# Reordering of the layer-1 mixer's tail schedule string (`TAIL`)

A Trainium2 kernel in Tile, reviewed for correctness before it was run.

## The reference

~~~python
import jax, jax.numpy as jnp
from jax import lax
import numpy as np
D_MODEL = 1024
BATCH = 1
SEQ = 256
DEPTH = 2
D_FF = 2816
EPS = 1e-6
NSA_HEADS = 8
NSA_KV_GROUPS = 2
HEAD_DIM = 64
NSA_WIDTH = NSA_HEADS * HEAD_DIM
KV_WIDTH = NSA_KV_GROUPS * HEAD_DIM
CMP_BLOCK = 32
CMP_STRIDE = 16
CMP_HIDDEN = 128
SLC_BLOCK = 64
RATIO = SLC_BLOCK // CMP_STRIDE
SLC_TOP_N = 16
WINDOW = 512
Q_BLOCK = 128
FORCE_BONUS = 1e4
CONV_WIDTH = 512
CONV_K = 3
IN_SIZES = (NSA_WIDTH, 3 * NSA_HEADS, KV_WIDTH, KV_WIDTH, KV_WIDTH, KV_WIDTH,
            KV_WIDTH, KV_WIDTH, CONV_WIDTH, CONV_WIDTH, CONV_WIDTH)
IN_COLS = sum(IN_SIZES)
IN_SPLITS = tuple(int(s) for s in np.cumsum(IN_SIZES)[:-1])
MIX_OUT = NSA_WIDTH + CONV_WIDTH
RWKV_HEAD = 64
RWKV_HEADS = D_MODEL // RWKV_HEAD
DECAY_LORA = 64
AAA_LORA = 64
GATE_LORA = 128
LNX_EPS = 64e-5
kernel_name = "hybrid_nsa_shortconv_rwkv7_macaron"
def rmsnorm(x, g):
    xf = x.astype(jnp.float32)
    y = xf * lax.rsqrt(jnp.mean(xf * xf, -1, keepdims=True) + EPS)
    return (y * g.astype(jnp.float32)).astype(x.dtype)
def macaron_half_ffn(x, pre_g, post_g, w_gate, w_up, w_down):
    h = rmsnorm(x, pre_g)
    h = (jax.nn.silu(h @ w_gate) * (h @ w_up)) @ w_down
    return x + 0.5 * rmsnorm(h, post_g)
def alibi_slopes(n):
    return 2.0 ** (-8.0 * jnp.arange(1, n + 1, dtype=jnp.float32) / n)
def masked_softmax(s, mask):
    s = jnp.where(mask, s.astype(jnp.float32), -jnp.inf)
    m = jnp.max(s, -1, keepdims=True)
    m = jnp.where(jnp.isfinite(m), m, 0.0)
    p = jnp.exp(s - m)
    return p / jnp.maximum(jnp.sum(p, -1, keepdims=True), 1e-30)
def compress_blocks(kv, pe, w1, w2):
    B, S, G, Dh = kv.shape
    halves = kv.reshape(B, S // CMP_STRIDE, CMP_STRIDE, G, Dh)
    blocks = jnp.concatenate([halves[:, :-1], halves[:, 1:]], axis=2)
    blocks = blocks + pe[None, None, :, None, :]
    nc = blocks.shape[1]
    flat = blocks.transpose(0, 1, 3, 2, 4).reshape(B, nc, G, CMP_BLOCK * Dh)
    return jax.nn.gelu(flat @ w1) @ w2
def nsa_attention(q, gates, kc, vc, k_slc, v_slc, k_win, v_win):
    B, S, H, Dh = q.shape
    G = kc.shape[2]
    R = H // G
    n_cmp = kc.shape[1]
    n_slc = S // SLC_BLOCK
    top_n = min(SLC_TOP_N, n_slc)
    slopes = alibi_slopes(H).reshape(G, R)
    cmp_end = jnp.arange(n_cmp) * CMP_STRIDE + (CMP_BLOCK - 1)
    qg = q.reshape(B, S, G, R, Dh) * (Dh ** -0.5)
    gg = gates.reshape(B, S, G, R, 3)
    kb = k_slc.reshape(B, n_slc, SLC_BLOCK, G, Dh).transpose(0, 3, 1, 2, 4)
    vb = v_slc.reshape(B, n_slc, SLC_BLOCK, G, Dh).transpose(0, 3, 1, 2, 4)
    gather = jax.vmap(jax.vmap(lambda blocks, ix: blocks[ix]))
    kw = jnp.pad(k_win, ((0, 0), (WINDOW, 0), (0, 0), (0, 0)))
    vw = jnp.pad(v_win, ((0, 0), (WINDOW, 0), (0, 0), (0, 0)))
    j = jnp.arange(n_slc)
    offs = jnp.arange(SLC_BLOCK)
    woffs = jnp.arange(Q_BLOCK + WINDOW) - WINDOW
    def query_block(qi):
        q0 = qi * Q_BLOCK
        t = q0 + jnp.arange(Q_BLOCK)
        qb = lax.dynamic_slice_in_dim(qg, q0, Q_BLOCK, axis=1)
        gb = lax.dynamic_slice_in_dim(gg, q0, Q_BLOCK, axis=1)
        d_cmp = t[:, None] - cmp_end[None, :]
        s = jnp.einsum("btgrd,bngd->bgrtn", qb, kc) - slopes[:, :, None, None] * d_cmp
        p_cmp = masked_softmax(s, d_cmp >= 0)
        o_cmp = jnp.einsum("bgrtn,bngd->btgrd", p_cmp.astype(vc.dtype), vc)
        imp = jnp.pad(p_cmp.sum(2), ((0, 0), (0, 0), (0, 0), (0, 1)))
        imp = imp.reshape(B, G, Q_BLOCK, n_slc, RATIO)
        last = imp[..., RATIO - 1]
        prev = jnp.pad(last, ((0, 0), (0, 0), (0, 0), (1, 0)))[..., :-1]
        imp = imp.sum(-1) - 0.5 * last + 0.5 * prev
        blk_t = (t // SLC_BLOCK)[:, None]
        forced = (j == 0) | (j == blk_t) | (j == blk_t - 1)
        imp = jnp.where(forced, imp + FORCE_BONUS, imp)
        imp = jnp.where(j <= blk_t, imp, -jnp.inf)
        _, idx = lax.top_k(imp, top_n)
        ks = gather(kb, idx)
        vs = gather(vb, idx)
        d_slc = t[:, None, None] - (idx[..., None] * SLC_BLOCK + offs)
        s = jnp.einsum("btgrd,bgtnld->bgrtnl", qb, ks) - slopes[:, :, None, None, None] * d_slc[:, :, None]
        mask = jnp.broadcast_to((d_slc >= 0)[:, :, None], s.shape)
        p = masked_softmax(s.reshape(B, G, R, Q_BLOCK, -1), mask.reshape(B, G, R, Q_BLOCK, -1))
        o_slc = jnp.einsum("bgrtm,bgtmd->btgrd", p.astype(vs.dtype),
                           vs.reshape(B, G, Q_BLOCK, top_n * SLC_BLOCK, Dh))
        kwb = lax.dynamic_slice_in_dim(kw, q0, Q_BLOCK + WINDOW, axis=1)
        vwb = lax.dynamic_slice_in_dim(vw, q0, Q_BLOCK + WINDOW, axis=1)
        kpos = q0 + woffs
        d_win = t[:, None] - kpos[None, :]
        mask = (d_win >= 0) & (d_win < WINDOW) & (kpos[None, :] >= 0)
        s = jnp.einsum("btgrd,bsgd->bgrts", qb, kwb) - slopes[:, :, None, None] * d_win
        p = masked_softmax(s, mask)
        o_win = jnp.einsum("bgrts,bsgd->btgrd", p.astype(vwb.dtype), vwb)
        return gb[..., 0:1] * o_cmp + gb[..., 1:2] * o_slc + gb[..., 2:3] * o_win
    out = lax.map(query_block, jnp.arange(S // Q_BLOCK))
    return out.transpose(1, 0, 2, 3, 4, 5).reshape(B, S, H * Dh)
def short_conv(b_gate, c_gate, u, conv_w, conv_b):
    z = c_gate * u
    y = lax.conv_general_dilated(z, conv_w[:, None, :].astype(z.dtype), window_strides=(1,),
                                 padding=[(CONV_K - 1, 0)],
                                 dimension_numbers=("NWC", "WIO", "NWC"),
                                 feature_group_count=z.shape[-1])
    return b_gate * (y + conv_b)
def nsa_shortconv_mixer(h, w_in, cmp_pe_k, cmp_w1_k, cmp_w2_k, cmp_pe_v, cmp_w1_v, cmp_w2_v,
                        conv_w, conv_b, w_out):
    B, S, _ = h.shape
    q, g, kc, vc, ks, vs, kw, vw, cb, cc, cu = jnp.split(h @ w_in, IN_SPLITS, axis=-1)
    kv = lambda t: t.reshape(B, S, NSA_KV_GROUPS, HEAD_DIM)
    kc = compress_blocks(kv(kc), cmp_pe_k, cmp_w1_k, cmp_w2_k)
    vc = compress_blocks(kv(vc), cmp_pe_v, cmp_w1_v, cmp_w2_v)
    o_nsa = nsa_attention(q.reshape(B, S, NSA_HEADS, HEAD_DIM),
                          jax.nn.sigmoid(g).reshape(B, S, NSA_HEADS, 3),
                          kc, vc, kv(ks), kv(vs), kv(kw), kv(vw))
    o_conv = short_conv(cb, cc, cu, conv_w, conv_b)
    return jnp.concatenate([o_nsa.astype(h.dtype), o_conv], axis=-1) @ w_out
def rwkv7_mixer(h, mu, w_r, w_k, w_v, w_o, w0, w_dec1, w_dec2, a0, w_a1, w_a2,
                w_g1, w_g2, k_k, k_a, r_k, lnx_g, lnx_b):
    B, S, D = h.shape
    H, N = RWKV_HEADS, RWKV_HEAD
    xx = jnp.pad(h, ((0, 0), (1, 0), (0, 0)))[:, :-1] - h
    xr, xw, xk, xv, xa, xg = [h + xx * mu[i] for i in range(6)]
    r = xr @ w_r
    k = xk @ w_k
    v = xv @ w_v
    w_log = -jax.nn.softplus(-(w0 + jnp.tanh(xw @ w_dec1) @ w_dec2)) - 0.5
    a = jax.nn.sigmoid(a0 + (xa @ w_a1) @ w_a2)
    g = jax.nn.sigmoid(xg @ w_g1) @ w_g2
    kk = (k * k_k).reshape(B, S, H, N).astype(jnp.float32)
    kk = kk * lax.rsqrt(jnp.maximum(jnp.sum(kk * kk, -1, keepdims=True), 1e-12))
    k = k * (1.0 + (a - 1.0) * k_a)
    decay = jnp.exp(-jnp.exp(w_log.astype(jnp.float32)))
    heads = lambda t: t.reshape(B, S, H, N).astype(jnp.float32).transpose(1, 0, 2, 3)
    xs = (heads(r), heads(decay), heads(k), heads(v), kk.transpose(1, 0, 2, 3), heads(a))
    def step(state, inp):
        r_t, w_t, k_t, v_t, kk_t, a_t = inp
        sa = jnp.einsum("bhij,bhj->bhi", state, -kk_t)
        state = (state * w_t[:, :, None, :] + sa[..., None] * (kk_t * a_t)[:, :, None, :]
                 + v_t[..., None] * k_t[:, :, None, :])
        return state, jnp.einsum("bhij,bhj->bhi", state, r_t)
    state0 = jnp.zeros((B, H, N, N), jnp.float32)
    _, y = lax.scan(step, state0, xs)
    y = y.transpose(1, 0, 2, 3)
    mean = jnp.mean(y, -1, keepdims=True)
    var = jnp.mean(jnp.square(y - mean), -1, keepdims=True)
    y = ((y - mean) * lax.rsqrt(var + LNX_EPS)).reshape(B, S, D) * lnx_g + lnx_b
    rh, kh, vh = (t.reshape(B, S, H, N).astype(jnp.float32) for t in (r, k, v))
    bonus = (jnp.sum(rh * kh * r_k, -1, keepdims=True) * vh).reshape(B, S, D)
    return ((y + bonus).astype(h.dtype) * g) @ w_o
def setup_inputs(seed: int = 0) -> dict:
    key = jax.random.key(seed)
    keys = iter(jax.random.split(key, 80))
    def nrm(shape, scale):
        return jax.random.normal(next(keys), shape, jnp.float32) * scale
    def unif(shape, lo, hi):
        return jax.random.uniform(next(keys), shape, jnp.float32, lo, hi)
    def gain(n=D_MODEL):
        return 1.0 + nrm((n,), 0.05)
    inp = {"x": nrm((BATCH, SEQ, D_MODEL), 1.0)}
    def add_ffn(p):
        inp[p + "_pre_g"] = gain()
        inp[p + "_post_g"] = gain()
        inp[p + "_w_gate"] = nrm((D_MODEL, D_FF), D_MODEL ** -0.5)
        inp[p + "_w_up"] = nrm((D_MODEL, D_FF), D_MODEL ** -0.5)
        inp[p + "_w_down"] = nrm((D_FF, D_MODEL), D_FF ** -0.5)
    add_ffn("l0_ffn1")
    inp["l0_mix_pre_g"] = gain()
    inp["l0_mix_post_g"] = gain()
    inp["l0_w_in"] = nrm((D_MODEL, IN_COLS), D_MODEL ** -0.5)
    for kvn in ("k", "v"):
        inp["l0_cmp_pe_" + kvn] = nrm((CMP_BLOCK, HEAD_DIM), 0.1)
        inp["l0_cmp_w1_" + kvn] = nrm((CMP_BLOCK * HEAD_DIM, CMP_HIDDEN), (CMP_BLOCK * HEAD_DIM) ** -0.5)
        inp["l0_cmp_w2_" + kvn] = nrm((CMP_HIDDEN, HEAD_DIM), CMP_HIDDEN ** -0.5)
    inp["l0_conv_w"] = nrm((CONV_K, CONV_WIDTH), 0.5)
    inp["l0_conv_b"] = nrm((CONV_WIDTH,), 0.02)
    inp["l0_w_out"] = nrm((MIX_OUT, D_MODEL), MIX_OUT ** -0.5)
    add_ffn("l0_ffn2")
    add_ffn("l1_ffn1")
    inp["l1_mix_pre_g"] = gain()
    inp["l1_mix_post_g"] = gain()
    inp["l1_mu"] = unif((6, D_MODEL), 0.0, 1.0)
    inp["l1_w_r"] = nrm((D_MODEL, D_MODEL), D_MODEL ** -0.5)
    inp["l1_w_k"] = nrm((D_MODEL, D_MODEL), D_MODEL ** -0.5)
    inp["l1_w_v"] = nrm((D_MODEL, D_MODEL), D_MODEL ** -0.5)
    inp["l1_w_o"] = nrm((D_MODEL, D_MODEL), D_MODEL ** -0.5)
    inp["l1_w0"] = unif((D_MODEL,), -6.0, 1.0)
    inp["l1_w_dec1"] = nrm((D_MODEL, DECAY_LORA), D_MODEL ** -0.5)
    inp["l1_w_dec2"] = nrm((DECAY_LORA, D_MODEL), 0.1 * DECAY_LORA ** -0.5)
    inp["l1_a0"] = nrm((D_MODEL,), 0.5)
    inp["l1_w_a1"] = nrm((D_MODEL, AAA_LORA), D_MODEL ** -0.5)
    inp["l1_w_a2"] = nrm((AAA_LORA, D_MODEL), 0.5 * AAA_LORA ** -0.5)
    inp["l1_w_g1"] = nrm((D_MODEL, GATE_LORA), D_MODEL ** -0.5)
    inp["l1_w_g2"] = nrm((GATE_LORA, D_MODEL), GATE_LORA ** -0.5)
    inp["l1_k_k"] = 0.85 + nrm((D_MODEL,), 0.05)
    inp["l1_k_a"] = 1.0 + nrm((D_MODEL,), 0.05)
    inp["l1_r_k"] = nrm((RWKV_HEADS, RWKV_HEAD), 0.1)
    inp["l1_lnx_g"] = gain()
    inp["l1_lnx_b"] = nrm((D_MODEL,), 0.02)
    add_ffn("l1_ffn2")
    return inp
def reference(x,
              l0_ffn1_pre_g, l0_ffn1_post_g, l0_ffn1_w_gate, l0_ffn1_w_up, l0_ffn1_w_down,
              l0_mix_pre_g, l0_mix_post_g, l0_w_in,
              l0_cmp_pe_k, l0_cmp_w1_k, l0_cmp_w2_k, l0_cmp_pe_v, l0_cmp_w1_v, l0_cmp_w2_v,
              l0_conv_w, l0_conv_b, l0_w_out,
              l0_ffn2_pre_g, l0_ffn2_post_g, l0_ffn2_w_gate, l0_ffn2_w_up, l0_ffn2_w_down,
              l1_ffn1_pre_g, l1_ffn1_post_g, l1_ffn1_w_gate, l1_ffn1_w_up, l1_ffn1_w_down,
              l1_mix_pre_g, l1_mix_post_g, l1_mu, l1_w_r, l1_w_k, l1_w_v, l1_w_o,
              l1_w0, l1_w_dec1, l1_w_dec2, l1_a0, l1_w_a1, l1_w_a2, l1_w_g1, l1_w_g2,
              l1_k_k, l1_k_a, l1_r_k, l1_lnx_g, l1_lnx_b,
              l1_ffn2_pre_g, l1_ffn2_post_g, l1_ffn2_w_gate, l1_ffn2_w_up, l1_ffn2_w_down):
    layers = [
        dict(ffn1=(l0_ffn1_pre_g, l0_ffn1_post_g, l0_ffn1_w_gate, l0_ffn1_w_up, l0_ffn1_w_down),
             norms=(l0_mix_pre_g, l0_mix_post_g),
             mixer=nsa_shortconv_mixer,
             mix=(l0_w_in, l0_cmp_pe_k, l0_cmp_w1_k, l0_cmp_w2_k, l0_cmp_pe_v, l0_cmp_w1_v,
                  l0_cmp_w2_v, l0_conv_w, l0_conv_b, l0_w_out),
             ffn2=(l0_ffn2_pre_g, l0_ffn2_post_g, l0_ffn2_w_gate, l0_ffn2_w_up, l0_ffn2_w_down)),
        dict(ffn1=(l1_ffn1_pre_g, l1_ffn1_post_g, l1_ffn1_w_gate, l1_ffn1_w_up, l1_ffn1_w_down),
             norms=(l1_mix_pre_g, l1_mix_post_g),
             mixer=rwkv7_mixer,
             mix=(l1_mu, l1_w_r, l1_w_k, l1_w_v, l1_w_o, l1_w0, l1_w_dec1, l1_w_dec2, l1_a0,
                  l1_w_a1, l1_w_a2, l1_w_g1, l1_w_g2, l1_k_k, l1_k_a, l1_r_k, l1_lnx_g, l1_lnx_b),
             ffn2=(l1_ffn2_pre_g, l1_ffn2_post_g, l1_ffn2_w_gate, l1_ffn2_w_up, l1_ffn2_w_down)),
    ]
    for i in range(DEPTH):
        p = layers[i]
        x = macaron_half_ffn(x, *p["ffn1"])
        pre_g, post_g = p["norms"]
        x = x + rmsnorm(p["mixer"](rmsnorm(x, pre_g), *p["mix"]), post_g)
        x = macaron_half_ffn(x, *p["ffn2"])
    return x
_drawn_inputs = setup_inputs
def setup_inputs(seed=0):
    import zlib
    import numpy as np
    out = dict(_drawn_inputs(seed))
    spreads = {}
    factors = {'l0_cmp_pe_k': 8.0,
     'l1_ffn1_post_g': 2.681,
     'l1_w_dec1': 8.0,
     'l1_w_dec2': 8.0,
     'l1_k_k': 2.756,
     'l1_lnx_b': 5.691,
     'l1_ffn2_pre_g': 3.381,
     'l1_ffn2_post_g': 4.571}
    for name, (base, spread) in spreads.items():
        noise = np.random.default_rng([zlib.crc32(name.encode()), seed]).standard_normal(out[name].shape)
        drawn = base * np.exp(spread * noise) if base else spread * noise
        out[name] = __import__('jax').numpy.asarray(drawn.astype(out[name].dtype))
    for name, factor in factors.items():
        out[name] = (out[name] * factor).astype(out[name].dtype)
    return out
~~~

## The kernel before

This version passed the check below.

Parts that the change does not touch are left out, as marked.

~~~python
from contextlib import ExitStack, contextmanager
from math import prod
import concourse.bass as bass
import concourse.tile as tile
from concourse import mybir
from concourse.masks import make_identity
F32 = mybir.dt.float32
F32R = mybir.dt.float32r
AF = mybir.ActivationFunctionType
ALU = mybir.AluOpType
AX = mybir.AxisListType.X
PSUM = bass.MemoryType.PSUM
P = 128
D = 1024
S = 256
KD = D // P
FF = 2816
KF = FF // P
EPS = 1e-6
KAPPA = 0.6065306597126334
def row_bcast(ap, n):
    return bass.AP(tensor=ap.tensor, offset=ap.offset, ap=[[0, P], [1, n]])
class Trunk:
    PIN = 15
    LAST = 4
    LEAD = (0, 4)
    SHQ = 2
    SH0 = 2
    PROJ = "fccfccccfcccmmfcmcfmmffcfcmfmfcmffcfffccmmmmffccc"
    ATT = "ffafaffafaffaaaafffaafffaafaaafaaafaafffaaafafafaffaffafffaafafafaafffaaafaaaafffffaffaafa"
    RE = 1
    VPIN = 5
    HSV = (0, 2, 3, 4, 7)
    HPIN = 1
    PRE = 14
    CA = 6
    CB = 11
    FILL = "vvvz-vvtvvvbvvvhth-vvvvtthvtvtvv-h-vv-h-"
    TAIL = ("vvvgvz0xxvxx0A00gAggsB0eA000aAy1a1y1a1aa1yBy11b1bb2B22b2B2b222ocpocc33cc33p3d/3dooddodqooo"
            "ooooooq")
    WIDE = (1, 3)
    HP = ((1, 0),)
    def __init__(self, tc, A, es):
        self.tc, self.nc, self.A = tc, tc.nc, A
        pool = lambda name, bufs, **kw: es.enter_context(tc.tile_pool(name=name, bufs=bufs, **kw))
        self.const = pool("const", 1)
        self.nlo = 0
        self.lead = None
        self.raws = pool("raws", 4)
        self.up = pool("up", 18)
        self.bp = pool("bp", 8)
        self.xp = pool("xp", 4)
        self.small = pool("small", 1)
        self.gains = pool("gains", 2)
        self.ps_mm = pool("ps_mm", 4, space=PSUM)
        self.ps_fl = pool("ps_fl", 2, space=PSUM)
        self.ps_tr = pool("ps_tr", 2, space=PSUM)
        self.ident = self.const.tile([P, P], F32, name="ident")
        make_identity(self.nc, self.ident)
        self.nhalf = self.const.tile([P, 1], F32, name="nhalf")
        self.nc.vector.memset(self.nhalf, -0.5)
        self.epsc = {}
        for e in (EPS, EPS / (0.5 * 0.5)):
            self.epsc[e] = self.const.tile([P, 1], F32, name="eps")
            self.nc.vector.memset(self.epsc[e], e)
        self.tail_of, self.held, self.later, self.free = {}, [], [], -4
        self.x = [self.const.tile([P, D], F32, name=f"x{m}") for m in range(2)]
    def bank(self):
        return self.ps_mm.tile([P, 512], F32, name="mm")
    def fbank(self):
        return self.ps_fl.tile([P, 512], F32, name="fl")
    def tbank(self):
        return self.ps_tr.tile([P, 512], F32, name="tr")
    def u(self, dt=F32):
        return self.up.tile([P, 1024], dt, name="u")
    def b8(self, dt=F32):
        return self.bp.tile([P, 2048], dt, name="b8")
    def b8k(self, dt=F32):
        return self.b8(dt)[:, :2048].rearrange("p (k s) -> p k s", s=S)
    def xn(self):
        return self.xp.tile([P, 1024], F32, name="xn")
    def sm(self, name, *shape, bufs=1):
        return self.small.tile([P] + list(shape), F32, name=name, bufs=bufs)
    def behind(self, engine):
        traced = self.nc.cur_bb.bb.instructions
        return self.tc.issue_after(next(i for i in reversed(traced) if i.engine == engine))
    @contextmanager
    def pe_after(self, ins):
        traced = self.nc.cur_bb.bb.instructions
        n = len(traced)
        yield
        for i in traced[n:]:
            if i.engine == mybir.EngineType.PE:
                self.tc.add_manual_dep(i, ins.ins.name, mybir.DependencyInfo(
                    mybir.DependencyClass.Sync, mybir.DependencyReason.DATA))
    @contextmanager
    def pe_in_order(self):
        traced = self.nc.cur_bb.bb.instructions
        n = len(traced)
        yield
        prev = None
        for i in traced[n:]:
            if i.engine == mybir.EngineType.PE:
                if prev is not None:
                    self.tc.add_manual_dep(i, prev.name, mybir.DependencyInfo(
                        mybir.DependencyClass.NoSync, mybir.DependencyReason.DATA))
                prev = i
    def paced(self, main, fill):
        for ins in main:
            step = object()
            with self.pe_after(ins) if ins is not None else ExitStack():
                step = next(fill, step)
    def packed(self):
        t = self.small.tile([P, 1296], F32, name="pk")
        used = [0]
        def piece(*shape):
            o, n = used[0], prod(shape)
            used[0] += n
            assert used[0] <= 1296
            ap = t[:, o:o + n]
            return ap if len(shape) == 1 else ap.rearrange({2: "p (a b) -> p a b", 3: "p (a b c) -> p a b c"}[len(shape)],
                                                           **dict(zip("ab", shape)))
        return piece
    def load_x(self, m):
        for sl in self.HALF:
            self.nc.sync.dma_start(self.x[m][:, sl], self.A["x"][0, m * P:(m + 1) * P, sl])
    def store_x(self, m):
        if m < 0:
            return
        for sl in self.HALF:
            self.nc.sync.dma_start(self.A["out"][0, m * P:(m + 1) * P, sl], self.x[m][:, sl])
    def gain_cols(self, name):
        nc = self.nc
        row, col, pt = self.xn()[0:KD, 0:P], self.sm("gcol", KD), self.tbank()
        nc.sync.dma_start(row, self.A[name].rearrange("(k p) -> k p", p=P))
        nc.tensor.transpose(pt[:, :KD], row, self.ident[0:KD, 0:KD])
        nc.vector.tensor_copy(col, pt[:, :KD])
        return col
    def hl_tiles(self):
        return [self.b8(F32R).rearrange("p (k i s) -> p k i s", k=4, i=2) for _ in range(2)]
    def hl(self, t, k, s=slice(0, S)):
        return tuple(t[k // 4][:, k % 4, i, s] for i in range(2))
    def norm_in(self, gname):
        hilo = []
        def start(m, first=False):
            if m < 0:
                hilo.extend([(self.gain_cols if first else self.gain)(gname), *self.hl_tiles()])
                return
            g, *hl = hilo
            if g.shape[1] == KD:
                self.hT_split(self.pre_norm(m), hl, m, g)
            else:
                hi, lo = self.hT_split(self.pre_norm(m, g), hl, m)
                if m == 0:
                    self.held[:2] = hi.ins, lo.ins
                else:
                    self.later = [hi.ins, lo.ins, self.tail_of["pow"]]
        return hilo, start
    def gain(self, name):
        t = self.gains.tile([P, D], F32, name="gain")
        self.nc.sync.dma_start(t, row_bcast(self.A[name], D))
        return t
    def kview(self, name):
        return self.A[name].rearrange("(k p) f -> p k f", p=P)
    def split(self, src, hi, lo):
        i = self.nc.scalar.activation(hi, src, AF.Copy)
        return i, self.nc.vector.tensor_sub(lo, src, hi.bitcast(F32))
    def split_u(self, src):
        self.free -= 1
        behind = self.held if self.free < 0 else []
        if self.free < -4:
            behind = behind + self.later
        with ExitStack() as es:
            for i in behind:
                es.enter_context(self.tc.issue_after(i))
            return self.split_free(src)
    def split_free(self, src):
        n = src.shape[1]
        hi, lo = (self.u(F32R)[:, :n * src.shape[2]].rearrange("p (a b) -> p a b", a=n) for _ in range(2))
        self.nlo += 1
        if n == 1 and src.shape[2] == 512:
            if self.nlo % 3 == 0:
                self.nc.vector.tensor_copy(hi, src)
                self.nc.gpsimd.tensor_sub(lo, src, hi.bitcast(F32))
            else:
                self.split(src, hi, lo)
            return hi, lo
        pool = self.share and self.nlo % self.share == 0 and self.free < -4
        self.nc.scalar.activation(hi, src, AF.Copy)
        ax = 1 if n > 1 else 2
        m = src.shape[ax] // (2 if pool else 1)
        for i in range(0, src.shape[ax], m):
            c = (slice(None),) * ax + (slice(i, i + m),)
            (self.nc.gpsimd if pool else self.nc.vector).tensor_sub(lo[c], src[c], hi[c].bitcast(F32))
        return hi, lo
    def load_w(self, src, nk, pieces, transfers=1):
        raw = self.raws.tile([P, nk, src.shape[2]], F32, name="raw")
        n = nk // transfers
        for i in range(0, nk, n):
            self.nc.sync.dma_start(raw[:, i:i + n, :], src[:, i:i + n, :])
        n = nk // pieces
        out = []
        for i in range(pieces):
            hi, lo = self.split_u(raw[:, i * n:(i + 1) * n, :])
            out += [(hi[:, k, :], lo[:, k, :]) for k in range(n)]
        return out
    def cols(self, src, spans):
        raw = self.raws.tile([P, KD, sum(w for _, w in spans)], F32, name="raw")
        o = 0
        for c, w in spans:
            self.nc.sync.dma_start(raw[:, :, o:o + w], src[:, :, c:c + w])
            o += w
        return raw
    def split_cols(self, raw, c0, n):
        nk = min(KD, 1024 // n)
        out = []
        for k0 in range(0, KD, nk):
            hi, lo = self.split_u(raw[:, k0:k0 + nk, c0:c0 + n])
            out += [(hi[:, k, :], lo[:, k, :]) for k in range(nk)]
        return out
    def mm3(self, out, a, b, start, stop):
        mm = self.nc.tensor.matmul
        mm(out, a[0], b[0], start=start, stop=False)
        mm(out, a[0], b[1], start=False, stop=False)
        mm(out, a[1], b[0], start=False, stop=stop)
    def rstd(self, ss):
        nc = self.nc
        r, r2 = self.sm("rstd", 1, bufs=8), self.sm("rstd2", 1, bufs=8)
        nc.scalar.activation(r, ss[1], AF.Identity, bias=ss[0])
        self.tail_of["pow"] = nc.gpsimd.tensor_tensor(r2, r, self.nhalf, op=ALU.pow).ins
        return r2
    def sum_in(self, ss, sq, src, scale, eps):
        s = self.sm("ss", 1, bufs=8)
        i = self.nc.scalar.activation(sq, src, AF.Square, scale=scale, accum_out=s)
        if not ss:
            e = self.sm("sse", 1, bufs=8)
            self.nc.vector.tensor_scalar(e, s, eps, None, op0=ALU.add)
            s = e
        ss.append(s)
        return i
    HALF = (slice(0, 512), slice(512, 1024))
# ... lines 242 to 405 left out
    def l0_body(self, ht, after):
        nc, A = self.nc, self.A
        self.share = self.SHQ
        V, T, G, SC = nc.vector, nc.tensor, nc.gpsimd, nc.scalar
        ident = self.ident
        H, NB = 8, 32
        BIG = 1e30
# ... lines 413 to 501 left out
        def features():
            raw = self.cols(win, [(536, 256)])
            w = [self.split_cols(raw, i * P, P) for i in range(2)]
            for n in "kv":
                w1[n] = self.raws.tile([P, 16, P], F32, name="raw")
# ... lines 507 to 587 left out
        def attend(m):
            L = (m + 1) * P
# ... lines 590 to 726 left out
    def l1_setup(self, st):
        nc, A = self.nc, self.A
        V, T, G = nc.vector, nc.tensor, nc.gpsimd
# ... lines 730 to 744 left out
        lw1 = self.raws.tile([P, 2, KD, P], F32, name="raw")
# ... lines 746 to 756 left out
    def l1_vraw(self, st, hh, i):
        raw = st["vraw"][hh, i] = self.raws.tile([P, 4, 512], F32, name="raw")
        self.nc.sync.dma_start(raw, self.kview("l1_w_v")[:, i * 4:i * 4 + 4, hh * 512:(hh + 1) * 512])
    def l1_start(self, st, m):
        V, SC = self.nc.vector, self.nc.scalar
# ... lines 762 to 780 left out
    def l1_body(self, st, after):
# ... lines 782 to 784 left out
        V, T, G, SC = nc.vector, nc.tensor, nc.gpsimd, nc.scalar
        ident = self.ident
        NC, CH, C = 8, 4, 64
# ... lines 788 to 803 left out
        sel = self.small.tile([P, NC, 16], F32R, name="sel")
# ... lines 805 to 820 left out
        VT, ZV = [], []
        def values(hh, m):
            if len(VT) == hh:
                VT.append(self.gains.tile([P, 2, 512], F32, name="gain"))
# ... lines 825 to 862 left out
        BK = lambda c: gk[c // 4][:, c % 4]
        KR = lambda c: kr_[c // 4][:, c % 4]
# ... lines 865 to 879 left out
        lw2 = self.raws.tile([P, 2, 1024], F32, name="raw")
# ... lines 881 to 936 left out
        dt = self.gains.tile([P, 1024], F32, name="gain")
        dt4 = dt.rearrange("p (t j h) -> p t j h", j=2, h=16)
        AM = []
# ... lines 940 to 1128 left out
        def affine(m):
            if not lnx:
                lnx.append(self.raws.tile([P, 2, 1024], F32, name="raw"))
# ... lines 1132 to 1146 left out
        YB = {}
# ... lines 1148 to 1266 left out
        def late(g, first=0):
            E = mybir.EngineType
# ... lines 1269 to 1284 left out
        parts |= dict(x=x64(0), y=x64(1), s=late(spread1()), e=late(parts["v"]), p=late(head_out(0)), q=head_out(1),
                      A=late(affine(0)), B=late(affine(1)), o=late(out))
        with self.pe_in_order():
            for p in self.TAIL:
                if p == "/":
                    self.share = 2
# ... lines 1291 to 1309 left out
_INS = ['x', 'l0_ffn1_pre_g', 'l0_ffn1_post_g', 'l0_ffn1_w_gate', 'l0_ffn1_w_up', 'l0_ffn1_w_down', 'l0_mix_pre_g', 'l0_mix_post_g', 'l0_w_in', 'l0_cmp_pe_k', 'l0_cmp_w1_k', 'l0_cmp_w2_k', 'l0_cmp_pe_v', 'l0_cmp_w1_v', 'l0_cmp_w2_v', 'l0_conv_w', 'l0_conv_b', 'l0_w_out', 'l0_ffn2_pre_g', 'l0_ffn2_post_g', 'l0_ffn2_w_gate', 'l0_ffn2_w_up', 'l0_ffn2_w_down', 'l1_ffn1_pre_g', 'l1_ffn1_post_g', 'l1_ffn1_w_gate', 'l1_ffn1_w_up', 'l1_ffn1_w_down', 'l1_mix_pre_g', 'l1_mix_post_g', 'l1_mu', 'l1_w_r', 'l1_w_k', 'l1_w_v', 'l1_w_o', 'l1_w0', 'l1_w_dec1', 'l1_w_dec2', 'l1_a0', 'l1_w_a1', 'l1_w_a2', 'l1_w_g1', 'l1_w_g2', 'l1_k_k', 'l1_k_a', 'l1_r_k', 'l1_lnx_g', 'l1_lnx_b', 'l1_ffn2_pre_g', 'l1_ffn2_post_g', 'l1_ffn2_w_gate', 'l1_ffn2_w_up', 'l1_ffn2_w_down']
_STAGES = [("ffn", "l0_ffn1"), ("l0_mix",), ("ffn", "l0_ffn2"),
           ("ffn", "l1_ffn1"), ("l1_mix",), ("ffn", "l1_ffn2")]
def kernel(**inputs):
# ... lines 1314 to 1318 left out
    for name in _INS:
        a = _np.ascontiguousarray(inputs[name])
        arrays[f"in_{name}_dram"] = a
        aps[name] = nc.dram_tensor(f"in_{name}_dram", a.shape, mybir.dt.from_np(a.dtype), kind="ExternalInput").ap()
    aps["out"] = nc.dram_tensor("out_0_dram", (1, S, D), F32, kind="ExternalOutput").ap()
# ... lines 1324 to 1328 left out
~~~

## The change

The edit changes the order in which the tail of the RWKV mixer interleaves its generators. The first step of `p` (`late(head_out(0))`) moves back, behind two steps of chunk 3, so that the chunk recurrence reaches the tensor engine sooner. The step lists of the other parts are meant to feed the same work in a tighter order. No arithmetic, tile or transfer is rewritten.

~~~diff
--- before.py
+++ after.py
@@ -35,9 +35,9 @@
     PRE = 14
     CA = 6
     CB = 11
     FILL = "vvvz-vvtvvvbvvvhth-vvvvtthvtvtvv-h-vv-h-"
-    TAIL = ("vvvgvz0xxvxx0A00gAggsB0eA000aAy1a1y1a1aa1yBy11b1bb2B22b2B2b222ocpocc33cc33p3d/3dooddodqooo"
+    TAIL = ("vvvgvz0xxvxx0A00gAggsB0eA000aAy1a1y1a1aa1yBy11b1bb2B22b2B2b222ococ33pcc33p3d/3dooddodqooo"
             "ooooooq")
     WIDE = (1, 3)
     HP = ((1, 0),)
     def __init__(self, tc, A, es):
~~~

## The check

The check is the build for the chip, then a run in the instruction-level simulator with its race detector on. The run must end, and the outputs must be finite and agree with the reference within bounds. The ways it can end:

A. it passes
B. a data race: two accesses to the same memory (SBUF, PSUM or DRAM) that nothing orders, a PSUM bank conflict among them
C. a semaphore race: a wait that different increments can meet, or an increment or clear that is not ordered with a wait and can change what the wait sees
D. deadlock or hang: instructions wait on each other for ever, whether the build finds the cycle, the simulator stops, or the run times out
E. NaN or inf turns up in an output or on the way
F. wrong values: finite, but they differ from the reference by more than the check allows
G. a read of memory that was never written or still holds another tile's data, or an access out of bounds
H. the build refuses the kernel: no space, an operand or instruction that the hardware rules do not allow, or a check of the builder such as low-precision accumulation
I. the chip stops the program with an error

## The review, before the run

Only `TAIL` changes. Each letter other than `/` appears to advance one generator of `parts`, and `with self.pe_in_order():` pins the traced PE order. Two properties matter: every part must still receive all its steps, and the new PE order must not cross a PSUM slot wait.

**Step counts**
- The changed span was `222ocpocc33cc33p3d` and is now `222ococ33pcc33p3d`. The old span after `222` has 15 characters and the new one has 14.
- `o` keeps 2 in the span and 14 overall. `p` keeps 2. `3` keeps 5 in the span and 6 overall.
- `c` falls from 5 to 4. A pure move of `p` would have left `ococc33pcc33p3d`.
- The sibling letters show what a complete count looks like over the whole string. `a` has 5, `b` has 5, `d` has 5, and `c` had 5.
- `0`, `1` and `2` have 8 each, and `3` has 6. `x`, `y`, `g`, `A` and `B` have 4 each. None of these changed.
- One chunk of four therefore gets one call fewer than its siblings.

**What the fifth call may do**
- The placement of `a`–`d` suggests per-chunk outputs. `p` (`head_out(0)`) starts after the last `a` and `b`. `q` (`head_out(1)`) starts after the last `d`.
- With `CH, C = 4, 64`, chunks 2 and 3 make up rows 128–255, so `q` would consume what `c` and `d` leave, probably through `YB`.
- Five calls fit four head groups plus a trailing evacuation, or four yields with code after the last.
- If that call does work, part of chunk 2's output is never written, and `head_out(1)` reads it anyway.
- The rotating pools (`up`, `bp`, `xp`, `gains`, PSUM) have been reused many times by then. The unwritten bytes would still belong to an earlier tile, which the simulator refuses.
- If the omitted call only extends a PSUM accumulation that another call closes, the result would be finite and wrong.
- A drain after the loop would run the step after `q` has been traced, too late for its reader. An exhaustion assertion or a missing dictionary key would stop the build.
- The edit is harmless only if the fifth `next` merely exhausts the generator. The shown code does not settle this, because the loop body after `self.share = 2` is left out.

**PE order and PSUM slots**
- `ps_mm` 4, `ps_fl` 2 and `ps_tr` 2 use all 8 banks, each tile being `[P, 512]` fp32, or 2 KiB.
- Previously one `c` preceded the first `p`. Now two `c` and two `3` steps do.
- If `c` needs a bank that only `head_out(0)` releases, and `late` puts that reader behind chunk 3's instructions, the fixed PE order could close a cycle.
- Similar interleavings already build. `a1y1a1aa1` runs chunk steps after two `a` calls, and `bb2B22b` does so mid-`b`. This risk is real but secondary.

**Checked and found safe**
- `p` still follows every `a` and `b`, so the inputs of `head_out(0)` are complete in trace order.
- Both `p` calls still precede the first `d`, and `q` still follows the last `d`.
- `/` keeps its place relative to the last `3` and the `d` steps, so the `share` switch for later splits is unchanged.
- No shape, dtype, DMA or semaphore code changes. Tile regenerates the waits from the traced accesses, so a data race or semaphore race is unlikely.
- Numerics are untouched if all steps run.

The least trusted place is the run `ococ33pcc33` in `TAIL`, which holds four `c` where five were used.

Chances: A 0.26, B 0.02, C 0.01, D 0.10, E 0.10, F 0.08, G 0.32, H 0.10, I 0.01.

Forecast: G.

## The result

The version read memory that it had not written, or went out of bounds.

~~~text
RuntimeError: Attempt to read data for sbuf tensor xn_8369 (id: 977) accessed memory that's potentially conflicting with
  - xn_6523 (line 81, 
~~~

## The repair

A later version passed the same check. Against the failing version:

~~~diff
--- before.py
+++ after.py
@@ -30,19 +30,19 @@
     ATT = "ffafaffafaffaaaafffaafffaafaaafaaafaafffaaafafafaffaffafffaafafafaafffaaafaaaafffffaffaafa"
     RE = 1
     VPIN = 5
     HSV = (0, 2, 3, 4, 7)
     HPIN = 1
     PRE = 14
     CA = 6
     CB = 11
     FILL = "vvvz-vvtvvvbvvvhth-vvvvtthvtvtvv-h-vv-h-"
-    TAIL = ("vvvgvz0xxvxx0A00gAggsB0eA000aAy1a1y1a1aa1yBy11b1bb2B22b2B2b222ococ33pcc33p3d/3dooddodqooo"
+    TAIL = ("vvvgvz0xxvxx0A00gAggsB0eA000aAy1a1y1a1aa1yBy11b1bb2B22b2B2b222ococc33pcc33p3d/3dooddodqooo"
             "ooooooq")
     WIDE = (1, 3)
     HP = ((1, 0),)
     def __init__(self, tc, A, es):
         self.tc, self.nc, self.A = tc, tc.nc, A
         pool = lambda name, bufs, **kw: es.enter_context(tc.tile_pool(name=name, bufs=bufs, **kw))
         self.const = pool("const", 1)
         self.nlo = 0
         self.lead = None
~~~

## Why

**The fault.** The edit moves the first `p` in `TAIL` and also drops one `c`. Before, the span after `222` is `ocpocc33cc33p3d`. Taking the first `p` out and putting it back after the first `33` gives `ococc33pcc33p3d`. The edit wrote `ococ33pcc33p3d`, one character short.

Over the whole string `c` goes from 5 to 4, while `a`, `b` and `d` stay at 5. The `for p in self.TAIL:` loop takes the string one letter at a time. Each letter appears to advance one generator, so the `c` part gets four steps where the passing version gave it five.

**How the message comes about.** The tool stops on a read of `xn_8369` whose bytes it still connects with `xn_6523`. In the numbered file, line 81 is the body of `xn`: `return self.xp.tile([P, 1024], F32, name="xn")`. Both tiles therefore share the tag `xn` in the pool `self.xp = pool("xp", 4)`, and a slot there passes from one tile to a later one.

Tile gives a tile its slot at its first write. The likely reading is that `xn_8369` was written in part, so it held a slot, and that a reader then touched a part which the missing `c` step should have filled. Those bytes still belonged to the earlier tile, and the simulator refuses such a read.

**The repair.** The later version adds exactly one `c`, turning `ococ33pcc33p3d` into `ococc33pcc33p3d`. No other line changes. The count returns to five, and the string equals the old one with only the first `p` moved.

This run decides between the two halves of the edit. The repaired version keeps `p` in its new place, behind three `c` and the first `33`, and passes. Moving `p` was therefore not the fault, and the shortened `c` list was. The repair is a cure: it brings back the omitted call and hides nothing from the checker.

**What stays open.**
- The generators and the loop body after `self.share = 2` are left out. Whether the fifth step never ran, or ran in a drain after its reader, is not settled.
- Which instruction read `xn_8369` is not shown. The second head output, `q=head_out(1)`, is a natural suspect because it follows every `c` and `d`, but this is inference.
- The message is cut off after `line 81, `, so any further tiles it named are not known.

## On a chip

Yes, very likely: with the step missing before its reader, the read would take whatever the earlier tile left in that SBUF slot, and the output would be wrong without an error. This rests on the code and the count of steps; no chip run is shown and no skill page is needed for it.

## The review in hindsight

The forecast was right. The step that decided it was counting the letters of `TAIL` before and after, which gave "`c` falls from 5 to 4", and writing out what a pure move of `p` would have produced. That string is the repair, character for character. Comparing `c` with its siblings `a`, `b` and `d`, all at five, showed that five was the regular count, though it could not rule out that a fifth call merely exhausts the generator.

The review then followed the loss through to the right symptom: a rotating pool, `xp` among those listed, whose unwritten bytes "would still belong to an earlier tile, which the simulator refuses". It named `head_out(1)` as the reader, which the run neither confirms nor denies.

The secondary risk, a cycle from the new PE order around `p`, did not occur. The failing version built and reached the simulator, and the repaired version, with `p` still behind the first `33` and one more `c` before it, passes.

## What to carry to other kernels

When a schedule is a string or list that advances generators, treat an edit to it as a permutation and count each symbol before and after. A lost symbol is a lost call and may be lost work, even though the edit looks like reordering. Compare the count with sibling parts that run the same kind of code, and look for a later reader of a rotating buffer, where the bytes may still belong to an earlier tile.
